# A change to a kernel

A Trainium2 kernel in raw Bass. Each change is traced through the code before it is run; then its result is given, and at the end why.

## The inputs

From the reference program:

~~~python
D_MODEL = 1024
BATCH = 1
SEQ = 256
DEPTH = 2
GRID_W = 64
NA_HEADS = 4
NA_HEAD_DIM = 64
NA_KH = 8
NA_KW = 16
NA_QB = 16
MLA_HEADS = 4
MLA_Q_LORA = 256
MLA_KV_LORA = 128
MLA_NOPE = 64
MLA_ROPE = 32
MLA_V = 64
GQA_HEADS = 8
GQA_KV_HEADS = 2
GQA_HEAD_DIM = 64
N_BRANCHES = 3
FFN_HIDDEN = -(-8 * D_MODEL // (3 * 256)) * 256
Q_BLOCK = 128
ROPE_THETA = 10000.0
AXIAL_THETA = 10000.0
NORM_EPS = 1e-6
N_MOD = 6
DEPTH_2 = 1
LRU_WIDTH = 512
LRU_BLOCKS = 8
LRU_BLOCK_DIM = LRU_WIDTH // LRU_BLOCKS
LRU_C = 8.0
CONV_WIDTH = 4
GDN_HEADS = 4
GDN_DK = 128
GDN_DV = 128
GDN_CHUNK = 64
SB_HEADS = 8
SB_DH = 64
SB_BLOCK = 128
GLA_HEADS = 4
GLA_DK = 128
GLA_DV = 128
GLA_GATE_RANK = 16
GLA_TAU = 16.0
GLA_CHUNK = 16
N_BRANCHES_2 = 4
BRANCH_WIDTH = 512
N_EXPERTS = 16
N_GROUPS = 4
EXPERTS_PER_GROUP = N_EXPERTS // N_GROUPS
TOP_K = 2
D_EXPERT = 512
LN_EPS = 1e-5
DN_ALPHA = (2 * DEPTH_2) ** 0.25
DN_BETA = (8 * DEPTH_2) ** -0.25
D_IN = sum(IN_SPLITS)
_drawn_inputs = setup_inputs
def setup_inputs(seed=0):
    out = dict(first_inputs(seed))
    for name, value in second_inputs(seed + 1).items():
        if name != "x":
            out[name + "_2"] = value
    return out
def setup_inputs(seed=0):
    import zlib
    import numpy as np
    out = dict(_drawn_inputs(seed))
    spreads = {}
    factors = {'mla_q_norm_g': 3.308, 'gqa_q_norm_g': 8.0, 'gqa_k_norm_g': 3.313, 'gdn_norm_w_2': 2.757}
    for name, (base, spread) in spreads.items():
        noise = np.random.default_rng([zlib.crc32(name.encode()), seed]).standard_normal(out[name].shape)
        drawn = base * np.exp(spread * noise) if base else spread * noise
        out[name] = __import__('jax').numpy.asarray(drawn.astype(out[name].dtype))
    for name, factor in factors.items():
        out[name] = (out[name] * factor).astype(out[name].dtype)
    return out
~~~

## The kernel

This version passes the check below. Parts that the changes do not touch are left out, as marked.

~~~python
import itertools
import math
import numpy as np
import concourse.bass as bass
from concourse import mybir
from contextlib import ExitStack
P = 128
D = 1024
S = 256
TILES = S // P
KD = D // P
DEPTH = 2
# ... lines 13 to 70 left out
        self.sem = new_sem(nc, name)
# ... lines 72 to 76 left out
def signal(ins, s):
    ins.then_inc(s.sem, 1)
    s.n += 1
# ... lines 80 to 168 left out
        self.wait = wait
        self.k, self.lhs, self.at, self.unit_width, self.k0, self.col0 = k, lhs, at, unit_width or UNIT_W, k0, col0
def program(nc, A, OUT):
    es = ExitStack()
    with es:
        def sb(name, shape, stack=es, dtype=FP):
            return stack.enter_context(nc.sbuf_tensor(name + LAYER[0], shape, dtype))
        ps = [es.enter_context(nc.psum_tensor(f"bank{b}", [P, 512], FP)) for b in range(8)]
# ... lines 177 to 253 left out
        class Norm:
# ... lines 255 to 291 left out
            def vector(self, dve):
                if self.middle is not None:
                    self.middle.vector_first(dve)
                if self.add is not None:
                    for q in range(2 * self.added_tiles, 4):
                        t, cut = q // 2, slice((q % 2) * 512, (q % 2) * 512 + 512)
# ... lines 298 to 356 left out
        def products(ring, job, out, pe=None, ready=None, chunks=None, first=True, last=True):
# ... lines 358 to 372 left out
        def project(tag, ring, jobs, banks=8, extra=None, pace=4, norm=None, ada=None, ada_banks=(6, 7)):
# ... lines 374 to 451 left out
        class Beside:
            def __init__(self, tag, ring, jobs, banks):
                self.ring, self.jobs, self.banks = ring, jobs, banks
                self.out_sem = {act: new_sem(nc, f"{tag}_{'act' if act else 'dve'}_out") for act in (True, False)}
                self.summed = new_sem(nc, f"{tag}_summed")
                self.issued, self.gone = 0, {True: 0, False: 0}
                n_summed, n_out = 0, {True: 0, False: 0}
                for job in jobs:
                    if not job.last:
                        n_summed += 1
                    job.ready = (ring.used, ring.uses(job.unit)) if job.last else (self.summed, n_summed)
                    n_out[job.act] += 1
                    job.left = (self.out_sem[job.act], n_out[job.act])
            def bank(self, g):
                job = self.jobs[g]
                return ps[self.banks[g % len(self.banks)]][:, 0:job.width if job.kind == "tok" else S]
            def multiply(self, pe, n):
                for g in range(self.issued, min(self.issued + n, len(self.jobs))):
                    job = self.jobs[g]
                    if g == 0 or self.jobs[g - 1].unit != job.unit:
                        self.ring.arrived(pe, job.unit)
                    if g >= len(self.banks):
                        pe.wait_ge(*self.jobs[g - len(self.banks)].left)
                    if job.wait is not None:
                        pe.wait_ge(*job.wait)
                    products(self.ring, job, self.bank(g)).then_inc(self.ring.used if job.last else self.summed, 1)
                    self.issued = g + 1
            def keep_busy(self, pe, n):
                g = self.issued
                if g >= len(self.banks):
                    pe.wait_ge(*self.jobs[g - len(self.banks)].left)
                keep_busy(self.banks[g % len(self.banks)], n)
            def leave(self, eng, act, upto):
                for g in range(self.gone[act], min(upto, len(self.jobs))):
                    job = self.jobs[g]
                    if job.act == act:
                        eng.wait_ge(*job.ready)
                        job.out(self.bank(g)).then_inc(self.out_sem[act], 1)
                    self.gone[act] = g + 1
# ... lines 491 to 634 left out
        def layers():
# ... lines 636 to 702 left out
            with ExitStack() as st:
# ... lines 704 to 742 left out
                for l in range(DEPTH):
                    LAYER[0] = f"_{l}"
                    mix_norm.append(SkewNorm("mix", [buf.sq[:, t, 0:D] for t in range(TILES)], buf.junk,
# ... lines 746 to 792 left out
        class LayerBuffers:
            def __init__(self, st):
# ... lines 795 to 808 left out
                with ExitStack() as shared:
                    self.turned = sb("turned", [P, KD, S], shared)
                    self.sq = sb("squares", [P, TILES, 1056], shared)
# ... lines 812 to 1072 left out
        def attention(l, ring, w, col, buf, proj, merge, ada):
# ... lines 1074 to 1076 left out
            ms, rs, kpe, kswap, sq, mla_v, prob, probT, stat = (buf.ms, buf.rs, buf.kpe, buf.kswap, buf.sq, buf.mla_v,
# ... lines 1078 to 1083 left out
            kfull = sq[:, :, 640:1024].rearrange("p t (h d) -> p t h d", h=4)
            cT = [[sq[:, t, 640 + c * P:640 + (c + 1) * P] for t in range(TILES)] for c in range(3)]
# ... lines 1086 to 1103 left out
            gates = Beside("gates", ring, [Job(w["gates"][b], "tok", t, 256, True,
# ... lines 1105 to 1128 left out
            def _(pe):
# ... lines 1130 to 1194 left out
                def mix(n):
                    values = heads[n][2]
                    pe.wait_ge(copied, n + 1)
                    for t in range(TILES):
                        for kt in range(TILES):
                            ins = nc.tensor.matmul(ps[2 + n % 2][:, t * 64:(t + 1) * 64],
                                                   probT[:, n % 2, kt, t * P:(t + 1) * P], values(kt),
# ... lines 1202 to 1228 left out
            def _(dve):
                def prepare():
                    done(dve, v.tensor_tensor(sq[:, :, :], p1[:, :, CQ:VC], p1[:, :, CQ:VC], ALU.mult), chain)
                    done(dve, v.tensor_reduce(ms[:, :, 0:1], sq[:, :, 0:256], AX, ALU.add), chain)
                    done(dve, v.tensor_reduce(ms[:, :, 1:2], sq[:, :, 256:384], AX, ALU.add), chain)
                    done(dve, v.tensor_reduce(ms[:, :, 2:12], sq[:, :, 416:1056].rearrange("p t (h d) -> p t h d", h=10),
# ... lines 1235 to 1241 left out
                    rotate(dve, chain, kpe[:, :, :, :], p1[:, :, KR:KR + 32].unsqueeze(2), const("mla_cos"),
                           const("mla_sin"), sq[:, :, 0:32].unsqueeze(2), 1, 1)
# ... lines 1244 to 1270 left out
                    rotate(dve, chain, qk, qk, const("ax_cos"), const("ax_sin"),
                           sq[:, :, 0:640].rearrange("p t (h d) -> p t h d", h=10), 10, 2)
# ... lines 1273 to 1372 left out
        class Merge:
# ... lines 1374 to 1527 left out
            def branch_out(self, dve, j):
                nb, b, t = self.BRANCH[j]
                cut = slice(512 * nb, 512 * nb + 512)
# ... lines 1531 to 1538 left out
            def output_out(self, dve, j):
                nb, t = self.OUT_ORDER[j]
                cut, part = slice(256 * nb, 256 * nb + 256), self.part[t][:, 256 * (nb % 2):256 * (nb % 2) + 256]
# ... lines 1542 to 1587 left out
        class FeedForward:
# ... lines 1589 to 1691 left out
            def add(self, dve, t, half):
                cut = slice(512 * half, 512 * half + 512)
# ... lines 1694 to 1869 left out
        def scaled_add(tag, factor):
            step = Count(nc, f"{tag}_added")
            with nc.Block() as block:
                @block.vector
                def _(dve):
                    for q in range(4):
                        t, cut = q // 2, slice((q % 2) * 512, (q % 2) * 512 + 512)
# ... lines 1877 to 1911 left out
        class FinalNorm:
# ... lines 1913 to 1927 left out
            def half_sum(self, act, t, half, junk):
                cut = slice(512 * half, 512 * half + 512)
# ... lines 1930 to 1978 left out
        def routing(ring, comb, member, key, rest, most, most_int, xP, G, st, ln_rows, scratch, g_ready, combined):
# ... lines 1980 to 2032 left out
            def vector(dve):
                def do(ins):
                    done(dve, ins, step)
                def first_max(onehot, values, rank_key, rank, n, signals=None):
                    bc = [P, TILES, n]
                    do(v.tensor_reduce(m[:, :, :], values, AX, ALU.max))
                    do(v.tensor_tensor(rank_key, values, m[:, :, :].broadcast_to(bc), ALU.is_equal))
# ... lines 2040 to 2090 left out
        def routed_experts(ring, comb, xP, G, st, scratch, route, g_ready, combined, final):
# ... lines 2092 to 2112 left out
            def slot_cut(g):
                return slice((g % 2) * P, (g % 2) * P + P)
# ... lines 2115 to 2118 left out
            with nc.Block() as block:
# ... lines 2120 to 2296 left out
                def _(dve):
                    def add(g, pieces):
                        for j in pieces:
                            t, cut = j // 2, slice((j % 2) * 512, (j % 2) * 512 + 512)
# ... lines 2301 to 2315 left out
                    for e in range(N + 1):
# ... lines 2317 to 2337 left out
                        if e and e % PER == 0:
                            for nb in range(2):
                                cut = slice(nb * 512, (nb + 1) * 512)
# ... lines 2341 to 2350 left out
        def woven(ring, beside, jobs_at, chains, split_after=()):
# ... lines 2352 to 2387 left out
        def mixer(ring, s1, U_A, U_QKV, U_GGATE, U_MERGE, U_SB, U_GLA, U_LGATE, U_BR, U_OUT, load_rows):
            v, a = nc.vector, nc.scalar
            first_sem = new_sem(nc, "recurrence_sems_from")
            yT = [None] * 4
            yT[0] = sb("y_lru", [P, 4, S], s1)
            yT[1] = sb("y_gdn", [P, 4, S], s1)
# ... lines 2394 to 2397 left out
            def arena(at, *shape):
                n = math.prod(shape)
                flat = arena_[:, at:at + n]
                if len(shape) == 2:
                    return flat.rearrange("p (a b) -> p a b", a=shape[0])
                if len(shape) == 3:
                    return flat.rearrange("p (a b c) -> p a b c", a=shape[0], b=shape[1])
                if len(shape) == 4:
                    return flat.rearrange("p (a b c d) -> p a b c d", a=shape[0], b=shape[1], c=shape[2])
                return flat
# ... lines 2408 to 2415 left out
            sq, sk, sv, q, k, vt = (inputs[:, i, :, :] for i in range(6))
            sv, vt = (z.rearrange("p c s -> p (c s)").rearrange("p (t d) -> p t d", t=TILES) for z in (sv, vt))
            def fm_jobs(pair, dst, at=0, func=None, all_act=False):
                def out(b, act):
                    d = dst[:, at + b, :]
                    return copy_out(act, d) if func is None else (lambda src: a.activation(d, src, func))
                return [Job(pair[b // 2], "fm", b % 2, S, all_act or b % 2 == 0 or func is not None,
                            out(b, all_act or b % 2 == 0 or func is not None)) for b in range(4)]
            def tok_jobs(pair, dst):
                return [Job(pair[i], "tok", t, 256, True, copy_out(True, dst[:, t, 256 * i:256 * i + 256]))
                        for i in range(2) for t in range(TILES)]
            def gate_jobs(n, dst):
                return [Job(U_MERGE[b], "tok", t, 256, True,
                            (lambda to: lambda src: a.activation(to, src, ACT.Tanh, scale=0.5))(
                                dst[:, t, 256 * (b % 8):256 * (b % 8) + 256]))
                        for b in range(4 * n, 4 * n + 4) for t in range(TILES)]
            with ExitStack() as s2:
                qkv, w_ax, work_ = arena(0, 12, S), arena(3 * D, 2, 4, P), arena(4 * D, 9, D)
                work = [work_[:, i, :] for i in range(9)] + [hT[:, 4 * i:4 * i + 4, :].rearrange("p c s -> p (c s)")
                                                             for i in range(2)]
                ain = work[4].rearrange("p (c s) -> p c s", c=4)
                cleared, w_ax_loaded = new_sem(nc, "lru_w_cleared"), new_sem(nc, "lru_w_loaded")
                def clear(pool):
                    pool.memset(w_ax[:, :, :, :], 0.0).then_inc(cleared, 1)
                def load_lru(sp):
                    sp.wait_ge(cleared, 1)
                    for i, name in enumerate(("rg_w_a_2", "rg_w_x_2")):
                        for half in range(2):
                            src = A[name][0, half:8:2, :, :].rearrange("c i j -> i c j")
                            sp.dma_start(w_ax[64 * half:64 * half + 64, i, :, 64 * half:64 * half + 64], src) \
                                .then_inc(w_ax_loaded, 16)
                    sp.dma_start(tables["second"][:, :], A["constants"][:, first_width:width]).then_inc(tables_loaded, 16)
                    sp.wait_ge(w_ax_loaded, 64)
                    sp.wait_ge(tables_loaded, 16)
                raw = arena(13 * D, P)
                raw_loaded, rest_loaded, tables_loaded = (new_sem(nc, n) for n in
                    ("raw_2_loaded", "small_2_loaded", "tables_loaded"))
                def load_first(sp):
                    ring.feed(sp, -1)
                    for name, at, rows in (("conv_a_w_2", CONV_A, 16), ("conv_a_b_2", CONV_B, 4), ("rg_b_a_2", B_A, 4),
                                           ("rg_b_x_2", B_X, 4), ("rg_lambda_2", LAM, 4), ("gdn_conv_w_2", CONV_G, 48),
                                           ("gdn_norm_w_2", GDN_N, 1), ("gla_b_gate_2", GLA_B, 4),
                                           ("gla_norm_w_2", GLA_N, 1)):
                        src = A[name]
                        src = src[0, :, :].rearrange("k (c p) -> (k c) p", p=P) if len(src.shape) == 3 else \
                            src.rearrange("o (c p) -> (o c) p", p=P)
                        sp.dma_start(raw[at:at + rows, :], src).then_inc(raw_loaded, 16)
                    sp.dma_start(small[:, :, 0:8], cols2("w_in_2", 2048, 2056)).then_inc(rest_loaded, 16)
                    sp.dma_start(small[:, :, 8:24], cols2("w_in_2", 5640, 5656)).then_inc(rest_loaded, 16)
                    sp.dma_start(w_up[:, :], A["gla_w_gate_up_2"][0, :, :]).then_inc(rest_loaded, 16)
                    sp.dma_start(hrow[:, 0:4], A["gdn_a_log_2"].broadcast_to([P, 4])).then_inc(rest_loaded, 16)
                    sp.dma_start(hrow[:, 4:8], A["gdn_dt_bias_2"].broadcast_to([P, 4])).then_inc(rest_loaded, 16)
                jobs = fm_jobs(U_A, ain)
                for i in range(3):
                    jobs += fm_jobs(U_QKV[i], qkv, 4 * i)
                small_done, small_out = new_sem(nc, "small_summed"), new_sem(nc, "small_out")
                def small_copy(act):
                    act.wait_ge(small_done, 1)
                    a.activation(tok8[:, :, :].rearrange("p t c -> p (t c)"), ps[7][:, 0:16], ACT.Copy).then_inc(small_out, 1)
                    a.activation(lrT[:, :], ps[7][0:16, S:2 * S], ACT.Copy).then_inc(small_out, 1)
                    a.activation(par[:, :], ps[7][:, P:P + 86], ACT.Copy).then_inc(small_out, 1)
                def small_products(pe):
                    pe.wait_ge(rest_loaded, 16 * 5)
                    pe.wait_ge(raw_loaded, 16 * 9)
                    nc.tensor.transpose(ps[7][:, P:P + 86], raw[0:86, :], ident[0:86, 0:86])
                    for t in range(TILES):
                        for c in range(KD):
                            ins = nc.tensor.matmul(ps[7][:, 8 * t:8 * t + 8], hT[:, c, t * P:(t + 1) * P], small[:, c, 0:8],
                                                   start=c == 0, stop=c == KD - 1)
                        for c in range(KD if t == 0 else 0):
                            nc.tensor.matmul(ps[7][0:16, S:2 * S], small[:, c, 8:24], hT[:, c, :],
                                             start=c == 0, stop=c == KD - 1)
                    ins.then_inc(small_done, 1)
                norm = Norm("final", s2, ring, U_A[0], row_gain=last_gain[:, :], late_gain=(gain_loaded, 16), junk=work_[:, 0, :])
                project("mix_in", ring, jobs, banks=7, norm=norm,
                        extra={"tensor": small_products, "scalar": small_copy, "gpsimd": clear,
                               "sync_first": load_first, "sync": load_lru})
                jobs = gate_jobs(0, gates_01) + gate_jobs(1, gates_01) + fm_jobs(U_SB[0], sq, all_act=True)
                jobs += fm_jobs(U_GGATE, yT[1], 0, ACT.Silu) + fm_jobs(U_SB[1], sk, all_act=True) + tok_jobs(U_SB[2], sv)
                jobs += fm_jobs(U_GLA[0], q, all_act=True) + fm_jobs(U_GLA[1], k, all_act=True) + tok_jobs(U_GLA[2], vt)
                lru_and_gdn(ring, Beside("rec", ring, jobs, (6, 7)), ain, qkv, work, par, w_ax, tok8, hrow, eps_col,
                            yT[0], yT[1], (CONV_A, CONV_B, B_A, B_X, LAM, CONV_G, GDN_N))
# ... lines 2498 to 2504 stand in the diff
            def merge_jobs(n, wait):
                jobs = []
                for nb in range(2):
                    for t in range(TILES):
                        def out(src, n=n, nb=nb, t=t):
                            at = (n % 2) * D + nb * 512
                            gate = (gates_01, gates_23)[n // 2][:, t, at:at + 512]
                            dst = m[:, t, nb * 512:nb * 512 + 512]
                            if n == 0:
                                return v.scalar_tensor_tensor(dst, gate, 1.0, src, ALU.add, ALU.mult)
                            done(v, v.scalar_tensor_tensor(part[:, :], gate, 1.0, src, ALU.add, ALU.mult), step)
                            return v.tensor_tensor(dst, dst, part[:, :], ALU.add)
                        jobs.append(Job(U_BR + 2 * n + nb, "tok", t, 512, False, out, k=4, lhs=yP[n],
                                        unit_width=512, wait=wait))
                return jobs
            gates = fm_jobs(U_LGATE, yT[3], 0, ACT.Silu) + gate_jobs(3, gates_23)
            gla(q, k, vt, lrT, w_up, par, eps_col, GLA_B, par[:, GLA_N:GLA_N + 1], yT[3], arena(6 * D, TILES, 4, 2 * P), arena(8 * D, 2, 16, P), sq, sk, sv, ring,
                Beside("gla_gates", ring, gates + merge_jobs(0, (early_lo.sem, 1)), (6, 7)), yT[0:2], early_lo, ring.uses(gates[-1].unit))
            inputs_st.close()
            with ExitStack() as s2:
                sb("offset_mixer_pair", [P, 8], s2)
                yP_ = sb("mixer_pair", [P, 2, 2, 4, S], s2, FR)
                yP += [yP_[:, n, :, :, :] for n in range(2)]
                split = LateSplit(ring, U_BR + 2, yT[2:4], yP[2:4])
                jobs = [job for n in range(1, 4) for job in merge_jobs(n, split.wait(n))]
                merged = jobs
                def after_merge(pe):
                    pe.wait_ge(*merged[-8].left)
                    keep_busy(len(merged) % 8, 6)
                project("mixer_merge", ring, jobs, norm=split, extra={"tensor": after_merge})
                jobs = []
                for nb in range(4):
                    for t in range(TILES):
                        cut = slice(nb * 256, nb * 256 + 256)
                        def out(src, t=t, cut=cut):
                            return v.scalar_tensor_tensor(x[:, t, cut], x[:, t, cut], 2 * ALPHA, src, ALU.mult, ALU.add)
                        jobs.append(Job(U_OUT + nb, "tok", t, 256, False, out))
                project("mixer_out", ring, jobs, banks=4, norm=OnlyTurn(ring, Turn("mixer_T", m, hP), U_OUT),
                        extra={"sync": load_rows})
            clear_semaphores(first_sem, new_sem(nc, "mixer_sems_to"))
        def cols2(name, c0, c1):
            return A[name][0, :, c0:c1].rearrange("(k p) n -> p k n", p=P)
        def lru_and_gdn(ring, beside, ain, qkv, work, par, w_ax, tok8, hrow, eps_col, y_lru, y_gdn, columns):
            v, a = nc.vector, nc.scalar
            CONV_A, CONV_B, B_A, B_X, LAM, CONV_G, GDN_N = columns
            def W(i):
                return work[i]
            def blocks4(i):
                return work[i].rearrange("p (c s) -> p c s", c=4)
            def g8(flat):
                return flat.rearrange("p (g s) -> p g s", g=8)
            def half(flat, b):
                return flat[:, 512 * b:512 * b + 512]
            XC, R, I, T, M, N = 0, 5, 6, 7, 8, 9
            xc = blocks4(XC)
            gdn_conv = [blocks4(i) for i in (1, 2, 3)]
            qT, kT, vT = (qkv[:, 4 * i:4 * i + 4, :].rearrange("p c s -> p (c s)") for i in range(3))
            ROW, DT, AT, ATT, AN, AM, U, TN, Y = 0, 2, 3, 4, 5, 6, 7, 8, 9
            KBE, KDEC, VB, WT, UU, QD, OT, SQ, RS = 5, 6, 2, 8, 9, 3, 5, 6, 7
            BETA, G, GC, BE, KD_, T1, T2 = range(7)
            bc, bc4 = [P, 8, P], [P, 4, P]
            levels = (2, 4, 8, 16, 32)
            with ExitStack() as st:
                cf = sb("lru_coef", [P, 4, 4], st)
                tg = sb("gdn_tok", [P, 7, 8], st)
                halves = sb("lru_half_bias", [P, 8], st)
                tq = [tg[:, i, :] for i in range(7)]
                states = [W(1)[:, 512 * i:512 * i + 512].rearrange("p (h d) -> p h d", h=4) for i in range(2)]
                new = W(10)[:, 0:512].rearrange("p (h d) -> p h d", h=4)
                def by_tile(i):
                    return tg[:, i, :].rearrange("p (h t) -> p t h", t=2)
                (tiny, conv, decayed, var_ready, driven, squared, scaled, decay_ready, spread, centred, lowered, masked,
                 attn, turned_out, started, mid_ready, u_ready, t_ready, q_ready, keyed, fresh, stepped, normed) = (
                    Count(nc, f"rec_dve_{n}") for n in
                    ("tiny", "conv", "lru_decay", "lru_var", "lru_in", "squares", "l2", "gdn_decay", "spread", "centred",
                     "lowered", "masked", "attn", "an", "inv_init", "inv_mid", "inv_u", "inv_t", "q_decayed", "keyed", "new", "state",
                     "norm"))
                (small_act, r_out, i_out, lru_exp, lru_root, silu_out, l2_log, l2_out, row_out, dt_out, y_out, v_out, w_out, u_out,
                 o_out, n_log, n_out) = (
                    Count(nc, f"rec_act_{n}") for n in
# ... lines 2585 to 2591 left out
                def tensor(pe):
# ... lines 2593 to 2675 left out
                    for n in range(4):
                        t, b0 = n // 2, 64 * (n % 2)
                        cut, state = slice(64 * n, 64 * n + 64), states[n % 2]
# ... lines 2679 to 2931 left out
                            done(dve, v.tensor_tensor(g8(W(dst))[:, 4 * b:4 * b + 4, :],
                                                      ps[b][:, :].rearrange("p (g s) -> p g s", g=4),
                                                      tq[col][:, 4 * b:4 * b + 4].unsqueeze(2).broadcast_to(bc4), ALU.mult), keyed)
                    yield
                    yield
                    uu = W(UU).rearrange("p (h t d) -> p h t d", h=4, t=2)
                    for n in range(4):
                        t, b0 = n // 2, 64 * (n % 2)
                        if n == 0:
                            dve.wait_ge(u_out.sem, 2)
                        dve.wait_ge(old_sum, n + 1)
                        if n >= 2:
                            dve.wait_ge(o_sum, n - 1)
                        done(dve, v.tensor_tensor(new[b0:b0 + 64, :, :], uu[b0:b0 + 64, :, t, :],
                                                  ps[2][b0:b0 + 64, :].rearrange("p (h d) -> p h d", h=4), ALU.subtract), fresh)
                        yield
                        if n < 3:
                            dve.wait_ge(add_sum, n + 1)
                            for h in range(4):
                                signal(v.scalar_tensor_tensor(states[(n + 1) % 2][:, h, :], states[n % 2][:, h, :],
                                                              blocks4(ROW)[:, h, 64 * n + 63:64 * n + 64],
                                                              ps[3][:, h * P:(h + 1) * P], ALU.mult, ALU.add), stepped)
                            dve.wait_ge(stepped.sem, stepped.n)
                        yield
                    y = y_gdn[:, :, :].rearrange("p c s -> p (c s)")
                    dve.wait_ge(o_out.sem, 2)
                    done(dve, v.tensor_tensor(W(SQ), W(OT), W(OT), ALU.mult), squared)
                    done(dve, v.scalar_tensor_tensor(y, W(OT), par[:, GDN_N:GDN_N + 1], y, ALU.mult, ALU.mult), normed)
                    yield
                    dve.wait_ge(n_out.sem, 1)
                    done(dve, v.tensor_tensor(y, y, W(RS), ALU.mult), normed)
                    yield
                jobs_at = [2] * 15 + [1, 1, 2, 1, 1] + [0] + [0, 1] * 4 + [0, 0] + [0, 0] + [1, 0] * 4 + [0] * 3
                woven(ring, beside, jobs_at, {"tensor": tensor, "scalar": scalar, "vector": vector})
        def stick_breaking(q, k, sv, y, temps, ring, beside):
            v, a = nc.vector, nc.scalar
            scale = 64 ** -0.5
            Wd, PAIRS = S + P, 4
            ab, score, keep, wt = (temps[:, i, :, :].rearrange("p b (h s) -> p b h s", h=2) for i in range(4))
            scored, cumed, mixed = (new_sem(nc, f"sb_pe_{n}") for n in ("scored", "cumed", "mixed"))
            scaled, prepped, floored, kept, added, masked, out = (
                Count(nc, f"sb_dve_{n}") for n in ("scaled", "prepped", "floored", "kept", "added", "masked", "out"))
            exped, logged, weighed = (Count(nc, f"sb_act_{n}") for n in ("exp", "log", "weights"))
            first = beside.jobs[0].unit
            last = beside.jobs[-1].unit
            def ends(z):
                return z.rearrange("p (c s) -> p c s", c=3)[:, 0:3:2, :]
            def split_by(i):
                return min(first + max(i, 1), ring.ahead(last, 1))
            strict = const("sb_strict").unsqueeze(1).broadcast_to([P, 2, P])
            with nc.Block() as block:
                @block.sync
                def _(sp):
                    ring.feed(sp, ring.ahead(last, 1))
                @block.tensor
                def _(pe):
                    for i in range(PAIRS + 2):
                        if i < PAIRS:
                            if i >= 1:
                                pe.wait_ge(scaled.sem, 2 * i)
                            for h in range(2):
                                kk, qq = k[64 * h:64 * h + 64, i, :], q[64 * h:64 * h + 64, i, :]
                                nc.tensor.matmul(ps[h][:, 0:S], kk[:, 0:P], qq, start=True, stop=True)
                                ins = nc.tensor.matmul(ps[h][:, S:Wd], kk[:, P:S], qq[:, P:S], start=True, stop=True)
                            ins.then_inc(scored, 1)
                            beside.multiply(pe, 1)
                        if 1 <= i <= PAIRS:
                            n = i - 1
                            if n >= 3:
                                pe.wait_ge(out.sem, n - 2)
                            pe.wait_ge(kept.sem, 3 * n + 3)
                            if n >= 1:
                                pe.wait_ge(added.sem, 2 * n)
                            for h in range(2):
                                kp, bank = keep[:, n % 2, h, :], ps[2 + h]
                                nc.tensor.matmul(bank[:, 0:S], const("sb_incl"), kp[:, 0:S], start=True, stop=False)
                                nc.tensor.matmul(bank[:, P:S], ones, kp[:, S:Wd], start=False, stop=True)
                                ins = nc.tensor.matmul(bank[:, S:Wd], const("sb_incl"), kp[:, S:Wd], start=True, stop=True)
                            ins.then_inc(cumed, 1)
                            beside.multiply(pe, 1)
                        if i >= 2:
                            n = i - 2
                            pe.wait_ge(masked.sem, 2 * n + 2)
# ... lines 3015 to 3021 stand in the diff
                            ins.then_inc(mixed, 1)
                @block.vector
                def _(dve):
                    for i in range(PAIRS + 2):
                        n = i - 1
                        if i < PAIRS:
                            dve.wait_ge(scored, i + 1)
                            zs, z = score[:, i % 2, :, :], ab[:, i % 2, :, :]
                            for h in range(2):
                                done(dve, v.tensor_scalar(zs[:, h, :], ps[h][:, 0:Wd], scale, None, ALU.mult), scaled)
                            v.scalar_tensor_tensor(z, zs, -1.0, zs, ALU.mult, ALU.min).then_inc(prepped.sem, 1)
                        ring.lo(dve, split_by(i))
                        if 1 <= i <= PAIRS:
                            dve.wait_ge(cumed, n + 1)
                            if n >= 2:
                                dve.wait_ge(mixed, n - 1)
                            for h in range(2):
                                signal(v.tensor_tensor(wt[:, n % 2, h, :], score[:, n % 2, h, :], ps[2 + h][:, 0:Wd], ALU.add), added)
                        if i < PAIRS:
                            dve.wait_ge(logged.sem, i + 1)
                            kp, lg = keep[:, i % 2, :, :], ab[:, i % 2, :, :]
                            done(dve, v.scalar_tensor_tensor(lg, score[:, i % 2, :, :], 0.0, lg, ALU.max, ALU.add), floored)
                            for h in range(2):
                                signal(v.scalar_tensor_tensor(ends(kp[:, h, :]), ends(lg[:, h, :]), -1.0, strict, ALU.mult, ALU.mult), kept)
                            signal(v.tensor_scalar(kp[:, :, P:S], lg[:, :, P:S], -1.0, None, ALU.mult), kept)
                        if 1 <= i <= PAIRS:
                            dve.wait_ge(weighed.sem, n + 1)
                            for h in range(2):
                                w = ends(wt[:, n % 2, h, :])
# ... lines 3051 to 3057 stand in the diff
                        ring.hi(act, split_by(i))
                        if i < PAIRS:
                            act.wait_ge(prepped.sem, i + 1)
                            z = ab[:, i % 2, :, :].rearrange("p h s -> p (h s)")
                            done(act, a.activation(z, z, ACT.Exp), exped)
                            signal(a.activation(z, z, ACT.Ln, bias=1.0), logged)
                        if i >= 1:
                            act.wait_ge(added.sem, 2 * i)
                            w = wt[:, (i - 1) % 2, :, :].rearrange("p h s -> p (h s)")
                            signal(a.activation(w, w, ACT.Exp), weighed)
                        beside.leave(act, True, 2 * i + 1)
        def gla(q, k, vt, lrT, w_up, par, eps_col, GLA_B, gain, y, vx_, states, free_q, free_k, free_v, ring, beside, early, early_lo, gate_used):
            v, a = nc.vector, nc.scalar
            flat = "p c s -> p (c s)"
            bc_, eb, kd = free_q.rearrange(flat), free_k.rearrange(flat), free_v.rearrange("p t d -> p (t d)")
            at = hT[:, 0:4, :].rearrange("p c (t s) -> p (c t) s", t=2)
            kt = hT[:, 4:8, :].rearrange("p c (t s) -> p (c t) s", t=2)
            vx = vx_.rearrange("p t h (a d) -> p t h a d", a=2)
            qf, kf = q.rearrange(flat), k.rearrange(flat)
            low, gated, cummed, spans, qk_ready, vx_ready, at_out, state_out, squared, normed = (
                Count(nc, f"gla_dve_{n}") for n in
                ("low", "log_gate", "cum", "span", "qk_ready", "vx", "attn", "state", "squared", "norm"))
            up_out, log_out, eb_out, kd_out, bc_out, kt_out, o_out, n_log, n_out = (
                Count(nc, f"gla_act_{n}") for n in ("up", "log", "eb", "kd", "bc", "kt", "o", "norm_log", "norm"))
            early_hi = Count(nc, "gla_early_hi")
            up_sum, qk_sum, kd_turned, kv_sum, o_sum, n_sum = (
                new_sem(nc, f"gla_pe_{n}") for n in ("up", "qk", "kd", "kv", "o", "norm"))
            def half(f, b):
                return f[:, 512 * b:512 * b + 512]
            def tensor(pe):
                for c in range(4):
                    ins = nc.tensor.matmul(ps[c // 2][:, (c % 2) * S:(c % 2 + 1) * S], w_up[:, c * P:(c + 1) * P],
                                           lrT[:, :], start=True, stop=True)
                ins.then_inc(up_sum, 1)
                for i in range(5):
                    if i == 3:
                        keep_busy(4, 11)
                    yield
                keep_busy(4, 11)
                pe.wait_ge(qk_ready.sem, 3)
                for g in range(8):
                    ins = nc.tensor.transpose(ps[4 + g // 4][:, (g % 4) * P:(g % 4 + 1) * P], kd[:, g * P:(g + 1) * P], ident)
                ins.then_inc(kd_turned, 1)
                for g in range(8):
                    ins = nc.tensor.matmul(ps[2 + g // 4][:, (g % 4) * P:(g % 4 + 1) * P], kf[:, g * P:(g + 1) * P],
                                           qf[:, g * P:(g + 1) * P], start=True, stop=True)
                ins.then_inc(qk_sum, 1)
                yield
                def updates(h):
                    for b in range(4):
                        if h >= 1:
                            pe.wait_ge(state_out.sem, 15 * (h - 1) + min(2 * b + 10, 15))
                        for i in range(2):
                            pr = b + 4 * i
                            t, b0 = pr // 4, 32 * (pr % 4)
                            ins = nc.tensor.matmul(ps[b][:, i * S:(i + 1) * S], kt[b0:b0 + 32, 2 * h + t, :],
                                                   vx[b0:b0 + 32, t, h, :, :].rearrange("p a d -> p (a d)"),
                                                   start=True, stop=True, tile_position=(b0, 0))
                        ins.then_inc(kv_sum, 1)
                def outputs(h):
                    if h >= 2:
                        pe.wait_ge(o_out.sem, h - 1)
                    bank = ps[4 + h % 2]
                    for t in range(TILES):
                        nc.tensor.matmul(bank[:, t * P:(t + 1) * P], vt[:, t, h * P:(h + 1) * P], at[:, 2 * h + t, :],
                                         start=t == 0, stop=False, skip_group_check=True)
                    for n in range(1, 16):
                        if n in (1, 5, 9, 13):
                            pe.wait_ge(state_out.sem, 15 * h + min(n + 3, 15))
                        ins = nc.tensor.matmul(bank[:, 16 * n:16 * n + 16], states[:, h % 2, n, :],
                                               q[:, h, 16 * n:16 * n + 16], start=False, stop=n == 15,
                                               skip_group_check=True)
                    ins.then_inc(o_sum, 1)
                for h in range(5):
                    if h == 0:
                        pe.wait_ge(at_out.sem, 2)
                        pe.wait_ge(kt_out.sem, 2)
                    if h < 4:
                        updates(h)
                    yield
# ... lines 3138 to 3261 left out
def kernel(**inputs):
# ... lines 3263 to 3266 left out
    arrays["in_constants"] = np.ascontiguousarray(np.concatenate(list(constants().values()), axis=1))
# ... lines 3268 to 3273 left out
~~~

## The check

Each version is built for the chip and then run in the instruction-level simulator with its race detector on. The run must end, and the outputs must be finite and agree with the reference within bounds. A version can fail by a data race, a semaphore race, a deadlock, NaN or inf, wrong values, a read of memory that it has not written, or a refusal by the build. The simulator fills memory that was never written with NaN and refuses most reads of bytes that still belong to an earlier tile.

## Change 1, to the kernel above

~~~diff
--- before.py
+++ after.py
@@ -2498,7 +2498,7 @@
             clear_semaphores(first_sem, new_sem(nc, "recurrence_sems_to"))
             first_sem = new_sem(nc, "mixer_sems_from")
             yT[2], yT[3], gates_23 = arena(0, 4, S), arena(D, 4, S), arena(2 * D, TILES, 2 * D)
-            stick_breaking(sq, sk, sv, yT[2], arena(6 * D, 4, 2, 2 * (S + P)), ring, Beside("sb_gates", ring, gate_jobs(2, gates_23), (6, 7)))
+            stick_breaking(sq, sk, sv, yT[2], arena(6 * D, 4, 2, 2 * (S + P)), ring, Beside("sb_gates", ring, gate_jobs(2, gates_23), (5, 6, 7)))
             m, part = arena(6 * D, TILES, D), arena(8 * D, 512)
             step, early_lo = Count(nc, "mixer_step"), Count(nc, "gla_early_lo")
             yP = [hP[:, :, 4 * n:4 * n + 4, :] for n in range(2)]
@@ -3015,7 +3015,8 @@
                             if n >= 2:
                                 pe.wait_ge(out.sem, n - 1)
                             for h in range(2):
-                                o, values = ps[4 + n % 2][64 * h:64 * h + 64, :], slice(64 * (2 * n + h), 64 * (2 * n + h) + 64)
+                                o = ps[4][64 * h:64 * h + 64, (n % 2) * S:(n % 2 + 1) * S]
+                                values = slice(64 * (2 * n + h), 64 * (2 * n + h) + 64)
                                 w = wt[:, n % 2, h, :]
                                 nc.tensor.matmul(o[:, 0:S], sv[:, 0, values], w[:, 0:S], start=True, stop=False)
                                 ins = nc.tensor.matmul(o[:, P:S], sv[:, 1, values], w[:, S:Wd], start=False, stop=True)
@@ -3051,7 +3052,7 @@
                                 signal(v.tensor_tensor(w, w, strict, ALU.mult), masked)
                         if i >= 2:
                             dve.wait_ge(mixed, i - 1)
-                            signal(v.tensor_copy(y[:, i - 2, :], ps[4 + (i - 2) % 2][:, 0:S]), out)
+                            signal(v.tensor_copy(y[:, i - 2, :], ps[4][:, (i % 2) * S:(i % 2 + 1) * S]), out)
                 @block.scalar
                 def _(act):
                     for i in range(PAIRS + 1):
~~~

### Trace

1. Hunks, in order.
   - Hunk 1: the `Beside("sb_gates", ...)` banks go from `(6, 7)` to `(5, 6, 7)`. This touches `ps[5]` and the `left` waits through `len(self.banks)`.
   - Hunk 2: the mix output `o` moves from `ps[4 + n % 2]` columns 0:256 to `ps[4]` columns `(n % 2) * S` onward. `values` is only split onto its own line.
   - Hunk 3: the VectorE copy into `y` reads the matching half of `ps[4]`.
   - No wait or increment is altered.

2. Hunk 1, the job count. `gate_jobs(2, ...)` gives b = 8..11 times two tiles, so 8 jobs with banks 5, 6, 7, 5, 6, 7, 5, 6. TensorE calls `beside.multiply(pe, 1)` once for i=0, twice for each of i=1..3 and once for i=4, so 8 in all. The first wait is at g=3, on job 0's `left`. ScalarE's `beside.leave(act, True, 2 * i + 1)` covers jobs up to 1, 3, 5, 7, 9, so all 8 leave.

3. Could the third bank cause a cycle or reuse a bank too early? g=3 is issued at TensorE i=2 and needs job 0, which leaves at ScalarE i=0. g=7 at i=4 needs job 4, which leaves at i=2. Every reuse is guarded by `pe.wait_ge(*self.jobs[g - len(self.banks)].left)` with the new length, and each wait now names an older job than before. With hunk 2 applied, no printed line of `stick_breaking` uses `ps[5]`: scores use banks 0 and 1, cumulation 2 and 3, mixing 4. The job width of 256 fits. Hunk 1 closes.

4. Hunk 2, shape and accumulation. `o` is 64 partitions by 256 columns; its halves 0:256 and 256:512 exactly fill a 512-column fp32 bank. h=0 writes quadrants 0-1 and h=1 quadrants 2-3. The `start=True` matmul clears bits for the whole bank on its quadrants, but the previous n's group in the other half has already issued its `stop=True` matmul, and TensorE matmuls complete in order. The clear leaves data alone, so no sum is lost.

5. Hunk 3, indices. At VectorE trip i the copied n is i-2, and `i % 2` equals `(i - 2) % 2`. The half read is the half written. `dve.wait_ge(mixed, i - 1)` covers that n. Values agree.

6. Does anything keep TensorE's write of n off bank 4 while VectorE copies n-1 from it? The guard is `if n >= 2: pe.wait_ge(out.sem, n - 1)`. It proves that copies 0..n-2 are done, which suits two banks. For n=1 there is no `out` wait at all.

7. Trip n=1, TensorE i=3. Its waits are `scaled` >= 6, `kept` >= 9, `added` >= 4 and `masked` >= 4. VectorE i=2 raises all of these before it reaches `dve.wait_ge(mixed, 1)` and the copy of n=0. The `n >= 3` wait in the cumulation does not apply at n=2. Beside waits concern ScalarE exits only, and no printed ScalarE wait depends on `out`. So the matmul into `ps[4][:, 256:512]` is unordered with the copy out of `ps[4][:, 0:256]`.

8. Middle trip n=2, TensorE i=4: `out` >= 1 covers copy 0 only. The cumulation of n=3 also asks `out` >= 1. `masked` >= 6 is raised by VectorE i=3 before copy 1. Copy 1 is again unordered with the write of n=2.

9. Last trip n=3, TensorE i=5: there is no score or cumulation work between mix 2 and mix 3. The waits are `masked` >= 8 and `out` >= 2. VectorE i=4 raises `masked` to 8 and then directly waits `mixed` >= 3 and copies n=2. Mix 2 needs only `masked` >= 6, and after `cumed` reaches 4 VectorE must still add, wait for ScalarE's Exp and mask. `mixed` = 3 is therefore likely already there. The same `masked` increment then releases both TensorE's write of columns 256:512 and VectorE's read of columns 0:256, on all four quadrants.

10. Do disjoint columns excuse this? The Trainium skill's page "PSUM — Partial Sum Buffer" says that a TensorE write and a VectorE access in one bank and quadrant collide even at disjoint columns, that the hardware does not arbitrate, and that guarding must be per bank and quadrant. So they do not. The old alternation between banks 4 and 5 kept these accesses apart.

11. Weighing: bank rotation, indices, accumulation bits and progress all hold. The missing order between mix n and copy n-1 in bank 4 is present for n=1, 2 and 3, and is a near-simultaneous overlap at n=3. The bytes themselves do not overlap, so only a check blind to banks would let it through. The forecast is a race reported as a PSUM bank conflict.

Verdict before the run: it fails with a data race (chance of passing: 10 in 100).

### Result

The version failed with a data race.

~~~text
PsumBankConflict: PSUM bank conflict (core 0): PE WRITE(bank4) and the earlier DVE READ(bank4) both use PSUM bank 4, partitions 0-31, and nothing orders them: the earlier instruction is DVE instruction #980 and engine PE is only synchronized with DVE instructions through #979.
Prior Instruction I-13117 : DVE TensorCopy wait:S[sb_pe_mixed]>=2 out=[dt.float32@mixer_arena_set+256:[[13440, 128], [1, 256]]] in=[dt.float32@bank4_set+256:[[512, 128], [1, 256]]]  update:S[sb_dve_out]++1
Current Instruction I-13029 :  PE Matmult wait:S[sb_dve_out]>=1 out=[dt.float32@bank4_set:[[512, 64], [1, 256]]] in=[dt.float32@mixer_arena_set+10752:[[13440, 128], [1, 256]], dt.float32@sb_gla_inputs_set+2304:[[6144, 128], [1, 64]]] start_tensor_calc=True stop_tensor_calc=False tile_size=(128, 64) tile_position=(0, 0) 
~~~

## Trying a fix

Step 8 found this pair: DVE #980, waiting `mixed` >= 2, is copy 1 reading bank 4 at +256; the PE Matmult, waiting `out` >= 1, is mix 2 at +0. PE is synchronized only through #979. Mix n needs `out` >= n, from n=1 on.

~~~diff
--- before.py
+++ after.py
@@ -3013,6 +3013,6 @@
                             n = i - 2
                             pe.wait_ge(masked.sem, 2 * n + 2)
-                            if n >= 2:
-                                pe.wait_ge(out.sem, n - 1)
+                            if n >= 1:
+                                pe.wait_ge(out.sem, n)
                             for h in range(2):
                                 o = ps[4][64 * h:64 * h + 64, (n % 2) * S:(n % 2 + 1) * S]
~~~

Each mix now starts after the previous copy has left bank 4, for n=1, 2 and 3. The risk is a cycle, but VectorE makes copy n-1 in trip n+1, needing `cumed` n+1 and `mixed` n, both raised in TensorE trips before mix n. Copy n is uncounted and follows mix n through `mixed`. The third gate bank stays guarded by `left`; left-out ring code is the remaining doubt. Chance of passing: 94 in 100.

The patched version passed the check.

The run confirms that the wait orders each mix behind the previous copy, with no new cycle; the patched version was not run on a chip. The patch cures the fault and adds only the order that one shared bank needs. It gives up the overlap of mix n with copy n-1 for n=2 and 3, and for n=1 too unless the left-out ring code already orders that pair. The third gate bank passed only together with the rest, so it is not proven alone. The printed lines show no other place to mend.

## Why change 1 failed

The deciding rule is on the Trainium skill's page "PSUM — Partial Sum Buffer": a TensorE write and a VectorE access in one bank and quadrant collide even at disjoint columns. Before the change `ps[4 + n % 2]` put neighbouring n in different banks, so waiting for copy n-2 sufficed. By that page an actual overlap raises an error and mostly spoils the read, so a run on the chip can go wrong too (not run).

The trace in hindsight. Step 8 decided it, and it holds.

Step 1 is false in "No wait or increment is altered": hunk 1 moves the `left` wait from job g-2 to job g-3, as step 3 itself uses.

Step 7 is false in "Beside waits concern ScalarE exits only": `multiply` also calls `self.ring.arrived(pe, job.unit)`, and VectorE runs `ring.lo(dve, split_by(i))`. Job 6 opens a new unit in TensorE trip i=3 before mix 1, so this may order mix 1 after copy 0. Its lines are left out, so n=1 stayed unproven there and in step 11. At i=4, job 7 shares job 6's unit, so n=2 has no such wait.

To carry over. When two alternating PSUM banks become two halves of one bank, recount the wait that frees the buffer: before each TensorE write, every earlier copy out of that bank's quadrants must be done, not only the copy of the same half.
